# Long statements re-laid across the projection, attention and MLP phases of the hybrid HGRN2 / forgetting-attention block kernel

A Trainium2 kernel in raw Bass, reviewed for correctness before it was run.

## The reference

~~~python
import jax, jax.numpy as jnp
from jax import lax
import numpy as np
D_MODEL = 1024
BATCH = 1
SEQ = 2048
DEPTH = 1
MIX_WIDTH = D_MODEL
HGRN_WIDTH = D_MODEL // 2
HGRN_EXPAND = 128
HGRN_HEADS = HGRN_WIDTH // HGRN_EXPAND
HGRN_DV = HGRN_WIDTH // HGRN_HEADS
HGRN_CHUNK = 64
FOX_WIDTH = MIX_WIDTH - HGRN_WIDTH
FOX_HEAD_DIM = 64
FOX_HEADS = FOX_WIDTH // FOX_HEAD_DIM
Q_BLOCK = 128
D_FF = 4 * D_MODEL
NORM_EPS = 1e-6
SPLIT_SIZES = (HGRN_WIDTH, HGRN_WIDTH, HGRN_WIDTH, HGRN_WIDTH,
               FOX_WIDTH, FOX_WIDTH, FOX_WIDTH, FOX_HEADS)
IN_COLS = sum(SPLIT_SIZES)
SPLIT_POINTS = tuple(int(v) for v in np.cumsum(SPLIT_SIZES)[:-1])
kernel_name = "hymba_hgrn2_fox_hybrid"
def rms_norm(x, w):
    xf = x.astype(jnp.float32)
    y = xf * lax.rsqrt(jnp.mean(xf * xf, axis=-1, keepdims=True) + NORM_EPS)
    return (y * w.astype(jnp.float32)).astype(x.dtype)
def layer_lower_bounds(lower_bounds):
    p = jax.nn.softmax(lower_bounds.astype(jnp.float32), axis=0)
    c = jnp.cumsum(p, axis=0)
    return c - c[0:1]
def hgrn2_mixer(q, f_pre, i_in, g, lb, norm_w):
    B, S, _ = q.shape
    nc = S // HGRN_CHUNK
    f = lb + (1.0 - lb) * jax.nn.sigmoid(f_pre.astype(jnp.float32))
    log_f = jnp.log(f)
    k = 1.0 - f
    qf = q.astype(jnp.float32) * (HGRN_EXPAND ** -0.5)
    vf = i_in.astype(jnp.float32)
    def to_chunks(t, d):
        t = t.reshape(B, nc, HGRN_CHUNK, HGRN_HEADS, d)
        return jnp.transpose(t, (1, 0, 3, 2, 4))
    qc = to_chunks(qf, HGRN_EXPAND)
    kc = to_chunks(k, HGRN_EXPAND)
    vc = to_chunks(vf, HGRN_DV)
    lfc = to_chunks(log_f, HGRN_EXPAND)
    causal = jnp.tril(jnp.ones((HGRN_CHUNK, HGRN_CHUNK), dtype=bool))
    def step(state, inp):
        qb, kb, vb, lfb = inp
        b = jnp.cumsum(lfb, axis=2)
        inter = jnp.einsum('bhtk,bhkv->bhtv', qb * jnp.exp(b), state)
        diff = b[:, :, :, None, :] - b[:, :, None, :, :]
        decay = jnp.exp(jnp.where(causal[None, None, :, :, None], diff, -jnp.inf))
        a = jnp.einsum('bhtk,bhsk,bhtsk->bhts', qb, kb, decay)
        intra = jnp.einsum('bhts,bhsv->bhtv', a, vb)
        b_last = b[:, :, -1:, :]
        new_state = (jnp.exp(b_last[:, :, 0, :])[..., None] * state
                     + jnp.einsum('bhsk,bhsv->bhkv', kb * jnp.exp(b_last - b), vb))
        return new_state, inter + intra
    s0 = jnp.zeros((B, HGRN_HEADS, HGRN_EXPAND, HGRN_DV), jnp.float32)
    _, o = lax.scan(step, s0, (qc, kc, vc, lfc))
    o = jnp.transpose(o, (1, 0, 3, 2, 4)).reshape(B, S, HGRN_HEADS, HGRN_DV)
    o = rms_norm(o, norm_w)
    gate = jax.nn.silu(g.astype(jnp.float32)).reshape(B, S, HGRN_HEADS, HGRN_DV)
    return (o * gate).reshape(B, S, HGRN_WIDTH).astype(q.dtype)
def fox_mixer(q, k, v, f_logit, f_bias, q_norm_w, k_norm_w):
    B, S, _ = q.shape
    def heads(t):
        return jnp.transpose(t.reshape(B, S, FOX_HEADS, FOX_HEAD_DIM), (0, 2, 1, 3)).astype(jnp.float32)
    qh = rms_norm(heads(q), q_norm_w) * (FOX_HEAD_DIM ** -0.5)
    kh = rms_norm(heads(k), k_norm_w)
    vh = heads(v)
    log_f = jax.nn.log_sigmoid(f_logit.astype(jnp.float32) + f_bias.astype(jnp.float32))
    c = jnp.cumsum(jnp.transpose(log_f, (0, 2, 1)), axis=-1)
    kpos = jnp.arange(S)
    def block(bi):
        start = bi * Q_BLOCK
        qb = lax.dynamic_slice_in_dim(qh, start, Q_BLOCK, axis=2)
        cb = lax.dynamic_slice_in_dim(c, start, Q_BLOCK, axis=2)
        s = jnp.einsum('bhqd,bhkd->bhqk', qb, kh) + (cb[..., :, None] - c[..., None, :])
        qpos = start + jnp.arange(Q_BLOCK)
        mask = kpos[None, :] <= qpos[:, None]
        p = jax.nn.softmax(jnp.where(mask[None, None], s, -jnp.inf), axis=-1)
        return jnp.einsum('bhqk,bhkd->bhqd', p, vh)
    o = lax.map(block, jnp.arange(S // Q_BLOCK))
    o = jnp.transpose(o, (1, 0, 3, 2, 4)).reshape(B, S, FOX_WIDTH)
    return o.astype(q.dtype)
def setup_inputs(seed: int = 0) -> dict:
    key = jax.random.key(seed)
    ks = jax.random.split(key, 12)
    f32 = jnp.float32
    x = jax.random.normal(ks[0], (BATCH, SEQ, D_MODEL), f32)
    lower_bounds = 0.1 * jax.random.normal(ks[1], (DEPTH, HGRN_WIDTH), f32)
    norm1_w = 1.0 + 0.02 * jax.random.normal(ks[2], (DEPTH, D_MODEL), f32)
    w_in = jax.random.normal(ks[3], (DEPTH, D_MODEL, IN_COLS), f32) * D_MODEL ** -0.5
    fox_f_bias = jax.random.uniform(ks[4], (DEPTH, FOX_HEADS), f32, minval=0.0, maxval=3.0)
    q_norm_w = 1.0 + 0.02 * jax.random.normal(ks[5], (DEPTH, FOX_HEAD_DIM), f32)
    k_norm_w = 1.0 + 0.02 * jax.random.normal(ks[6], (DEPTH, FOX_HEAD_DIM), f32)
    hgrn_norm_w = 1.0 + 0.02 * jax.random.normal(ks[7], (DEPTH, HGRN_DV), f32)
    w_out = jax.random.normal(ks[8], (DEPTH, MIX_WIDTH, D_MODEL), f32) * MIX_WIDTH ** -0.5
    norm2_w = 1.0 + 0.02 * jax.random.normal(ks[9], (DEPTH, D_MODEL), f32)
    w_up = jax.random.normal(ks[10], (DEPTH, D_MODEL, D_FF), f32) * D_MODEL ** -0.5
    w_down = jax.random.normal(ks[11], (DEPTH, D_FF, D_MODEL), f32) * D_FF ** -0.5
    return {"x": x, "lower_bounds": lower_bounds, "norm1_w": norm1_w, "w_in": w_in,
            "fox_f_bias": fox_f_bias, "q_norm_w": q_norm_w, "k_norm_w": k_norm_w,
            "hgrn_norm_w": hgrn_norm_w, "w_out": w_out, "norm2_w": norm2_w,
            "w_up": w_up, "w_down": w_down}
def reference(x, lower_bounds, norm1_w, w_in, fox_f_bias, q_norm_w, k_norm_w,
              hgrn_norm_w, w_out, norm2_w, w_up, w_down):
    lbs = layer_lower_bounds(lower_bounds)
    for l in range(DEPTH):
        h = rms_norm(x, norm1_w[l])
        proj = jnp.einsum('bsd,dc->bsc', h, w_in[l])
        hq, hf, hi, hg, fq, fk, fv, ff = jnp.split(proj, SPLIT_POINTS, axis=-1)
        o_a = hgrn2_mixer(hq, hf, hi, hg, lbs[l], hgrn_norm_w[l])
        o_b = fox_mixer(fq, fk, fv, ff, fox_f_bias[l], q_norm_w[l], k_norm_w[l])
        mix = jnp.concatenate([o_a, o_b], axis=-1)
        x = x + jnp.einsum('bsc,cd->bsd', mix, w_out[l])
        h2 = rms_norm(x, norm2_w[l])
        u = jax.nn.relu(jnp.einsum('bsd,df->bsf', h2, w_up[l]))
        x = x + jnp.einsum('bsf,fd->bsd', u * u, w_down[l])
    return x
_drawn_inputs = setup_inputs
def setup_inputs(seed=0):
    import zlib
    import numpy as np
    out = dict(_drawn_inputs(seed))
    spreads = {}
    factors = {'q_norm_w': 8.0, 'k_norm_w': 8.0, 'hgrn_norm_w': 6.681, 'norm2_w': 3.372}
    for name, (base, spread) in spreads.items():
        noise = np.random.default_rng([zlib.crc32(name.encode()), seed]).standard_normal(out[name].shape)
        drawn = base * np.exp(spread * noise) if base else spread * noise
        out[name] = __import__('jax').numpy.asarray(drawn.astype(out[name].dtype))
    for name, factor in factors.items():
        out[name] = (out[name] * factor).astype(out[name].dtype)
    return out
~~~

## The kernel before

This version passed the check below.

Parts that the change does not touch are left out, as marked.

~~~python
from contextlib import ExitStack
import concourse.bass as bass
from concourse import mybir
F32 = mybir.dt.float32
F32R = mybir.dt.float32r
ALU = mybir.AluOpType
ACT = mybir.ActivationFunctionType
AX = mybir.AxisListType
P = 128
BANK = 512
S = 2048
DM = 1024
DT = DM // P
TT = S // P
HH = 4
FH = 8
FD = 64
DFF = 4 * DM
EPS = 1e-6
NT = 5
V_, FQ_, FK_, FV_, G_ = range(NT)
START = 1
class Ring:
# ... lines 24 to 27 left out
    def landed(self, n):
        return 16 * (n // self.slots + 1)
def wait_alone(eng, sem, value, passed):
    eng.wait_ge(sem, value)
    eng.sem_inc(passed, 1)
def place_under(nc, names, shapes):
    with ExitStack() as early:
        return [early.enter_context(nc.sbuf_tensor(name, shape, F32)) for name, shape in zip(names, shapes)]
# ... lines 36 to 39 left out
def constants(nc, ctx):
    def sb(name, shape, dt=F32):
        return ctx.enter_context(nc.sbuf_tensor(name, shape, dt))
# ... lines 43 to 54 left out
    for name in ("small_in", "pool_made", "act_made", "dve_made"):
        c[name] = ctx.enter_context(nc.semaphore("const_" + name))
# ... lines 57 to 63 left out
def pool_constants(nc, pool, c):
    nc.gpsimd.memset(c["ident"][:], 0.0).then_inc(c["pool_made"], 1)
    pool.wait_ge(c["pool_made"], 1)
    nc.gpsimd.affine_select(out=c["ident"][:], in_=c["ident"][:], compare_op=ALU.not_equal, fill=1.0,
# ... lines 68 to 76 left out
def dve_weights(nc, dve, c):
    made, work = c["dve_made"], c["lb_work"]
    dve.wait_ge(c["small_in"], 64)
    nc.vector.tensor_tensor(work[:, 0, :], c["lb"][:], c["lb"][:], ALU.subtract).then_inc(made, 1)
    nc.vector.tensor_scalar(c["qk_w"][:, 0, :], c["qk_w"][:, 0, :], -1.0, None, ALU.mult).then_inc(made, 1)
    nc.vector.tensor_scalar(c["qk_w"][:, 1, :], c["qk_w"][:, 1, :], float(FD) ** 0.5, None, ALU.mult).then_inc(made, 1)
    nc.vector.tensor_scalar(c["hgrn_w"][:], c["hgrn_w"][:], float(P) ** 0.5, None, ALU.mult).then_inc(made, 1)
def dve_lower_bounds(nc, dve, c):
    made, work = c["dve_made"], c["lb_work"]
    dve.wait_ge(c["act_made"], 1)
    nc.vector.reciprocal(work[:, 2, :], work[:, 1, :]).then_inc(made, 1)
    dve.wait_ge(made, 5)
    nc.vector.tensor_tensor(work[:, 0, :], work[:, 1, :], work[:, 2, :], ALU.mult).then_inc(made, 1)
    dve.wait_ge(made, 6)
    nc.vector.tensor_tensor(c["lb"][:], work[:, 0, :], work[:, 0, :], ALU.subtract).then_inc(made, 1)
    dve.wait_ge(made, 7)
    nc.vector.tensor_scalar(c["one_minus_lb"][:], c["lb"][:], -1.0, 1.0, ALU.mult, ALU.add).then_inc(made, 1)
    dve.wait_ge(made, 8)
def bcast(row, n):
    return bass.AP(tensor=row.tensor, offset=row.offset, ap=[[0, P], [1, n]])
def project(nc, ctx, c, inp, tok_out, ch_out, cum_out):
    NW = 16
    NRAW = 2
    CH = 7
    COLS = [1024, 2048, 2560, 3072, 1536, 0, 512]
    FF = 3584
    raw_ring, x_ring = Ring(NRAW), Ring(2)
    def sem(name):
        return ctx.enter_context(nc.semaphore("p_" + name))
    x_in = [sem(f"x_in{k}") for k in range(2)]
    raw_in = [sem(f"raw_in{k}") for k in range(NRAW)]
    stored = [sem(f"stored{k}") for k in range(4)]
    first_in = [sem(f"first_in{k}") for k in range(DT // 2)]
    w1_in, ff_in, squared, rstd_step, scaled, tp_ready = (sem(n) for n in ("w1_in", "ff_in", "squared", "rstd_step", "scaled", "tp_ready"))
    ht_hi_done, ht_lo_done, w_hi_done, w_lo_done, w_used = (sem(n) for n in ("ht_hi", "ht_lo", "w_hi", "w_lo", "w_used"))
    bias_in, ff_ready, gate_act, gate_dve, cum_stored = (sem(n) for n in ("bias_in", "ff_ready", "gate_act", "gate_dve", "cum_stored"))
    ffw_hi_done, ffw_lo_done, w1_scaled = sem("ffw_hi"), sem("ffw_lo"), sem("w1_scaled")
    acc_ready, banks_free, act_out, summed, qk_rstd, dve_step = (
        sem(n) for n in ("acc_ready", "banks_free", "act_out", "summed", "qk_rstd", "dve_step"))
    with ExitStack() as own:
        def sb(name, shape, dt=F32):
            return own.enter_context(nc.sbuf_tensor("p_" + name, shape, dt))
        ht_hi, ht_lo = sb("ht_hi", [P, DT, S], F32R), sb("ht_lo", [P, DT, S], F32R)
        w_hi = sb("w_hi", [P, NW, BANK], F32R)
        _, first_raw = place_under(nc, ["p_w_lo_low", "p_first_raw"], [[P, DT, BANK]] * 2)
        w_lo = sb("w_lo", [P, NW, BANK], F32R)
        raw = sb("raw", [P, NRAW, BANK])
        stage = sb("stage", [P, 4, BANK])
        xt = sb("xt", [P, 2, DM])
        w1 = sb("w1", [P, DM])
        work = sb("work", [P, BANK])
        ff_raw, ff_hi, ff_lo = sb("ff_raw", [P, DT, FH]), sb("ff_hi", [P, DT, FH], F32R), sb("ff_lo", [P, DT, FH], F32R)
        f_bias, one = sb("f_bias", [FH, 1]), sb("one", [FH, 1])
        gate = xt[0:FH].rearrange("h a b -> h (a b)")
        ss, rstd = sb("ss", [P, 2, 2]), sb("rstd", [P, 2])
        qss, qrs = sb("qss", [P, 2, FH]), sb("qrs", [P, 2, FH])
        acc = own.enter_context(nc.psum_tensor("p_acc", [P, 4, BANK], F32))
        tp = own.enter_context(nc.psum_tensor("p_tp", [P, 4, BANK], F32))
# ... lines 135 to 151 left out
        def _(sp):
            def load_x(t, slot):
                sp.dma_start(xt[:, slot, :], x_tiles[t]).then_inc(x_in[slot], 16)
            def load_piece(m):
                ch, d = divmod(m, DT)
                if m >= DT + NRAW:
                    sp.wait_ge(w_lo_done, m - NRAW + 1)
                sp.dma_start(raw[:, m % NRAW, :], w_in[:, d, COLS[ch]:COLS[ch] + BANK]).then_inc(raw_in[m % NRAW], 16)
            load_x(0, 0)
            for j in range(4):
                sp.sem_inc(stored[j], 16 * START)
            sp.dma_start(w1[:], bcast(inp["norm1_w"], DM)).then_inc(w1_in, 16)
            for k in range(DT // 2):
                sp.dma_start(first_raw[:, 2 * k:2 * k + 2, :],
                             w_in[:, 2 * k:2 * k + 2, COLS[0]:COLS[0] + BANK]).then_inc(first_in[k], 16)
                if k == 0:
                    load_x(1, 1)
            sp.dma_start(ff_raw[:], w_in[:, :, FF:FF + FH]).then_inc(ff_in, 16)
            load_small(nc, sp, c, inp)
            with nc.allow_non_contiguous_dma(reason="8 values"):
                sp.dma_start(f_bias[:], inp["fox_f_bias"].rearrange("l h -> h l")).then_inc(bias_in, 16)
            sp.wait_ge(tp_ready, 1)
            load_x(2, 0)
            for ch in range(CH):
                def body(i, j, last):
                    if ch == 0 and not (last and j >= 1):
                        sp.wait_ge(tp_ready, 4 * i + j + 2)
                        load_x(4 * i + j + 3, (j + 1) % 2)
                    for m in piece_beside(ch, i, j):
# ... lines 181 to 192 left out
                if ch == NT:
                    sp.wait_ge(gate_dve, 5)
                    sp.dma_start(cum_out, gate).then_inc(cum_stored, 16)
            for j in range(4):
                sp.wait_ge(stored[j], 16 * (START + 4 * CH))
            sp.wait_ge(cum_stored, 16)
        @block.gpsimd
        def _(pool):
            def tile_rstd(t, slot):
                pool.wait_ge(squared, 2 * t + 2)
                nc.gpsimd.tensor_tensor(rstd[:, slot:slot + 1], ss[:, slot, 0:1], ss[:, slot, 1:2],
                                        ALU.add).then_inc(rstd_step, 1)
                pool.wait_ge(rstd_step, 3 * t + 1)
                nc.gpsimd.tensor_tensor(rstd[:, slot:slot + 1], rstd[:, slot:slot + 1], c["eps_dm"][:],
# ... lines 207 to 221 left out
            for ch in range(CH):
                def body(i, j, last):
                    if ch == 0 and not (last and j >= 2):
                        tile_rstd(4 * i + j + 2, j % 2)
                    if ch in (FQ_, FK_):
                        n = 16 * (ch - 1) + 4 * i + j
                        pool.wait_ge(summed, n + 1)
                        nc.gpsimd.tensor_tensor(qrs[:, j % 2, :], qss[:, j % 2, :], c["eps_fd"][:],
                                                ALU.add).then_inc(qk_rstd, 1)
                        pool.wait_ge(qk_rstd, 2 * n + 1)
                        nc.gpsimd.tensor_tensor(qrs[:, j % 2, :], qrs[:, j % 2, :], c["neg_half"][:],
# ... lines 233 to 237 left out
        def _(act):
            def square_tile(i, j):
                act.wait_ge(x_in[j % 2], 16 * (2 * i + j // 2 + 1))
                for half in range(2):
                    act.wait_ge(squared, 2 * (4 * i + j) + half)
                    nc.scalar.activation(work[:], xt[:, j % 2, half * BANK:(half + 1) * BANK], ACT.Square,
                                         accum_out=ss[:, j % 2, half:half + 1]).then_inc(squared, 1)
            def tile_hi(t, slot):
                act.wait_ge(tp_ready, t + 1)
                nc.scalar.copy(ht_hi[:, :, bass.ds(t * P, P)], tpv[:, slot]).then_inc(ht_hi_done, 1)
            def cut_hi(m):
                if m < DT:
                    act.wait_ge(first_in[m // 2], 16)
                else:
                    act.wait_ge(raw_in[m % NRAW], raw_ring.landed(m - DT))
                if m >= NW:
                    ch, d = divmod(m - NW, DT)
                    if d == DT - 1:
                        act.wait_ge(acc_ready, 16 * (ch + 1))
                    else:
                        act.wait_ge(w_used, (DT - 1) * ch + d + 1)
                nc.scalar.copy(w_hi[:, m % NW, :], raw_piece(m)).then_inc(w_hi_done, 1)
            def log_sigmoid():
                act.wait_ge(gate_dve, 1)
                nc.scalar.activation(gate_ps, gate, ACT.Abs).then_inc(gate_act, 1)
                act.wait_ge(gate_act, 1)
                nc.scalar.activation(gate_ps, gate_ps, ACT.Exp, scale=-1.0).then_inc(gate_act, 1)
# ... lines 265 to 275 left out
            act_constants(nc, act, c)
            act.wait_ge(ff_in, 16)
            nc.scalar.copy(ff_hi[:], ff_raw[:]).then_inc(ffw_hi_done, 1)
            for ch in range(CH):
# ... lines 280 to 298 left out
        def _(dve):
            def scale_tile(t, slot):
                dve.wait_ge(rstd_step, 3 * t + 3)
                nc.vector.scalar_tensor_tensor(xt[:, slot, :], xt[:, slot, :], rstd[:, slot:slot + 1], w1[:],
                                               ALU.mult, ALU.mult).then_inc(scaled, 1)
            def tile_lo(t, slot):
                dve.wait_ge(ht_hi_done, t + 1)
                nc.vector.tensor_tensor(ht_lo[:, :, bass.ds(t * P, P)], tpv[:, slot],
                                        ht_hi[:, :, bass.ds(t * P, P)].bitcast(F32), ALU.subtract).then_inc(ht_lo_done, 1)
            def cut_lo(m):
                dve.wait_ge(w_hi_done, m + 1)
                nc.vector.tensor_tensor(w_lo[:, m, :], raw_piece(m), w_hi[:, m, :].bitcast(F32), ALU.subtract).then_inc(w_lo_done, 1)
            def gate_logits():
                dve.wait_ge(bias_in, 16)
                dve.wait_ge(ff_ready, 1)
                nc.vector.tensor_scalar(gate, gate_ps, f_bias[:, 0:1], None, ALU.add).then_inc(gate_dve, 1)
            def gate_sums():
                dve.wait_ge(gate_act, 3)
                nc.vector.tensor_scalar(gate, gate, 0.0, None, ALU.min).then_inc(gate_dve, 1)
                dve.wait_ge(gate_dve, 2)
                nc.vector.tensor_tensor(gate, gate, gate_ps, ALU.subtract).then_inc(gate_dve, 1)
                nc.vector.memset(one[:], 1.0).then_inc(gate_dve, 1)
                dve.wait_ge(gate_dve, 4)
                nc.vector.tensor_tensor_scan(gate, one[:, 0:1].broadcast_to([FH, S]), gate, 0.0, ALU.mult, ALU.add).then_inc(gate_dve, 1)
            dve.sem_inc(banks_free, 4)
            dve.wait_ge(w1_in, 16)
            nc.vector.tensor_scalar(w1[:], w1[:], float(DM) ** 0.5, None, ALU.mult).then_inc(w1_scaled, 1)
            dve.wait_ge(w1_scaled, 1)
            scale_tile(0, 0)
            for m in range(4):
                cut_lo(m)
            scale_tile(1, 1)
            tile_lo(0, 0)
            for m in range(4, DT):
                cut_lo(m)
            dve_weights(nc, dve, c)
            for ch in range(CH):
                def body(i, j, last):
                    n = 16 * ch + 4 * i + j
                    if ch == 0:
                        if not (last and j == 3):
                            tile_lo(4 * i + j + 1, (j + 1) % 2)
                        if not (last and j >= 2):
                            scale_tile(4 * i + j + 2, j % 2)
                    if ch == NT and isinstance(i, int) and i == 2 and j == 0:
# ... lines 344 to 349 left out
                    if ch in (FQ_, FK_):
                        k = n - 16 * FQ_
                        dve.wait_ge(act_out, k + 1)
                        nc.vector.tensor_reduce(qss[:, j % 2, :], work[:].rearrange("p (h e) -> p h e", h=FH),
                                                AX.X, ALU.add).then_inc(summed, 1)
                    dve.wait_ge(stored[j], 16 * (START + 4 * ch + i))
                    if ch in (V_, FV_):
                        nc.vector.tensor_copy(dst, src).then_inc(banks_free, 1)
                    elif ch in (FQ_, FK_):
                        heads = dst.rearrange("p (h e) -> p h e", h=FH)
                        nc.vector.tensor_tensor(heads, src.rearrange("p (h e) -> p h e", h=FH),
                                                c["qk_w"][:, ch - FQ_:ch - FQ_ + 1, :].broadcast_to([P, FH, FD]),
                                                ALU.mult).then_inc(dve_step, 1)
                        dve.wait_ge(dve_step, k + 1)
                        dve.wait_ge(qk_rstd, 2 * k + 2)
                        nc.vector.tensor_tensor(heads, heads, qrs[:, j % 2, :].unsqueeze(2).broadcast_to([P, FH, FD]),
                                                ALU.mult).then_inc(banks_free, 1)
                    elif ch == G_:
                        k = n - 32
                        dve.wait_ge(act_out, 32 + n - 16 * G_ + 1)
                        nc.vector.tensor_tensor(dst, src, work[:], ALU.mult).then_inc(dve_step, 1)
                        dve.wait_ge(dve_step, 32 + n - 16 * G_ + 1)
                        nc.vector.tensor_tensor(dst.rearrange("p (h e) -> p h e", h=HH),
                                                dst.rearrange("p (h e) -> p h e", h=HH),
                                                c["hgrn_w"][:].unsqueeze(1).broadcast_to([P, HH, P]),
                                                ALU.mult).then_inc(banks_free, 1)
                    elif ch == NT:
                        nc.vector.tensor_scalar(dst, src, float(P) ** -0.5, None, ALU.mult).then_inc(banks_free, 1)
                    else:
                        dve.wait_ge(act_out, 48 + n - 16 * (CH - 1) + 1)
                        nc.vector.tensor_scalar(dst, work[:], c["one_minus_lb"][:, bass.ds(i, 1)],
                                                c["lb"][:, bass.ds(i, 1)], ALU.mult, ALU.add).then_inc(banks_free, 1)
                each_group(dve, body)
        @block.tensor
        def _(pe):
            def transpose_tile(t, slot):
                pe.wait_ge(scaled, t + 1)
                for d in range(DT):
                    last = nc.tensor.transpose(tpv[:, slot, d, :], xt[:, slot, d * P:(d + 1) * P], c["ident"][:])
                last.then_inc(tp_ready, 1)
            pe.wait_ge(c["pool_made"], 2)
            transpose_tile(0, 0)
            def token_major(ch, first):
                for t in range(TT):
# ... lines 394 to 400 left out
                    for d in range(DT):
                        s = DT * (ch % 2) + d
                        if t == 0:
                            pe.wait_ge(w_lo_done, DT * ch + d + 1)
                        m = three_pass(nc, acc[:, t % 4, :], ht_hi[:, d, tok], ht_lo[:, d, tok], w_hi[:, s, :],
                                       w_lo[:, s, :], d == 0, d == DT - 1)
# ... lines 407 to 436 left out
LV = 7
UN = BANK // P
def recurrence(nc, ctx, c, tok_in, ch_in, mix_out):
    def sem(name):
        return ctx.enter_context(nc.semaphore("r_" + name))
# ... lines 442 to 448 left out
    with ExitStack() as own:
        def sb(name, shape, dt=F32):
            return own.enter_context(nc.sbuf_tensor("r_" + name, shape, dt))
        def ps(name, shape):
            return own.enter_context(nc.psum_tensor("r_" + name, shape, F32))
# ... lines 454 to 490 left out
        EXPONENTS = ((), (0, 1, 2, 3), (4, 5, 6), (7,), ())
# ... lines 492 to 771 left out
KB = S // P
QG = KB // 4
FAR = 2.0 ** 100
# ... lines 775 to 786 left out
S_RING, T_RING, LAG = 3, 4, 3
LO_AFTER = 1
S_ITEMS = sum(len(tile_parts(i)) for i in range(KB))
T_ITEMS = sum(4 * g + 4 for g in range(QG))
PREP = 3 * QG
RING = T_ITEMS + PREP + QG
# ... lines 793 to 851 left out
def attention(nc, ctx, c, tok_in, cum_in, mix_out):
    def sem(name):
        return ctx.enter_context(nc.semaphore("a_" + name))
# ... lines 855 to 862 left out
    with ExitStack() as own:
        def sb(name, shape, dt=F32):
            return own.enter_context(nc.sbuf_tensor("a_" + name, shape, dt))
        def ps(name, shape):
            return own.enter_context(nc.psum_tensor("a_" + name, shape, F32))
# ... lines 868 to 882 left out
        o_ps = ps("o", [P, BANK])
        def load(sp, h):
            for dst, group, done in ((kraw, FK_, k_in), (qraw, FQ_, q_in), (vraw, FV_, v_in)):
                sp.dma_start(dst[:], tok_in[group, :, :, bass.ds(h.n * FD, FD)].rearrange("t p e -> p t e")).then_inc(done, 16)
        def load_gate(sp, h):
            row = cum_in[bass.ds(h.n, 1), :].partition_broadcast(P)
            sp.dma_start(cb[:, h.slot:h.slot + 1, :], row).then_inc(cb_in[h.slot], 16)
        def cut_pair(eng, ops, raw, hi, lo, counter, count, done):
            ops.tensor_copy(hi, raw[:]).then_inc(counter, 1)
            eng.wait_ge(counter, count)
            ops.tensor_tensor(lo, raw[:], hi.bitcast(F32), ALU.subtract).then_inc(done, 1)
        def cut_k(eng, ops, counter, count):
            cut_pair(eng, ops, kraw, kcat[:, :, 0, :], kcat[:, :, 1, :], counter, count, k_cut)
        def cut_q(eng, ops, counter, count):
            ops.tensor_copy(qcat1[:, :, 1, :], qraw[:]).then_inc(q_cut, 1)
            cut_pair(eng, ops, qraw, qcat1[:, :, 0, :], qcat2[:, :, 0, :], counter, count, q_cut)
            ops.tensor_tensor(qcat2[:, :, 1, :], qraw[:], qcat1[:, :, 0, :].bitcast(F32), ALU.subtract).then_inc(q_cut, 1)
        def cut_v(eng, ops, h, counter, count):
            cut_pair(eng, ops, vraw, vcat[:, h.slot, :, 0:FD], vcat[:, h.slot, :, FD:P], counter, count, v_cut)
        def unit_places(h, u):
            part, quarter = u // QG, u % QG
            return (kcat, qcat1, qcat2)[part], (kst, q1, q2)[part][:, h.slot, quarter * BANK:(quarter + 1) * BANK], range(4 * quarter, 4 * quarter + 4)
        def unit_out(act, h, u, slot, ring):
            act.wait_ge(t_ready, ring + 1)
            nc.scalar.copy(unit_places(h, u)[1], t_ps[slot][:]).then_inc(u_out, 1)
        def unit_in(pe, h, u, slot):
            cat, _, tiles = unit_places(h, u)
            if u == 0:
                pe.wait_ge(k_cut, h.n + 1)
            elif u == QG:
                pe.wait_ge(q_cut, 3 * (h.n + 1))
            for k, t in enumerate(tiles):
                m = nc.tensor.matmul(t_ps[slot][:, k * P:(k + 1) * P], cat[:, t].rearrange("p two e -> p (two e)"), ident_r[:],
                                     start=True, stop=True)
            m.then_inc(t_ready, 1)
        first_head = Head(0, 0, 0)
        block = own.enter_context(nc.Block())
        class At:
            def __init__(self, h, order, before):
                first = before is None
                after = order is TAIL
                self.score = S_ITEMS * h.n
                self.block = 0 if first else T_ITEMS * h.n - KB
# ... lines 926 to 931 left out
        TAIL = with_lows(head_order(tail=True))
        FIRST, MIDDLE, LAST = (with_lows(order) for order in (head_order(first=True), head_order(), head_order(last=True)))
# ... lines 934 to 944 left out
        def last_item(i):
            return sum(len(tile_parts(k)) for k in range(i + 1))
        def queries(g, kb):
            return max(0, kb - 4 * g) * P
        def owner(h, before):
            return h.last() if before else h
        @block.sync
        def _(sp):
# ... lines 953 to 971 left out
            for n in range(2):
                sp.wait_ge(stored[n], 16 * (START + FH // 2))
        @block.gpsimd
        def _(pool):
# ... lines 976 to 1032 left out
        def _(dve):
            def run(h, order, at):
                ring = folds = s = 0
                for item in order:
# ... lines 1037 to 1056 left out
                    elif kind == "lo":
# ... lines 1058 to 1060 left out
                        nc.vector.tensor_tensor(pt_lo[:, n % 4, j0:], t_ps[(at.slot + unit) % T_RING][:, j0:],
                                                pt_hi[:, n % 4, j0:].bitcast(F32), ALU.subtract).then_inc(t_lo, 1)
                    elif kind == "fold":
                        _, before, g = item
# ... lines 1065 to 1071 left out
                        nc.vector.tensor_tensor(stage[:, o.slot, 4 * g:4 * g + 4, :],
                                                t_ps[slot][:, 0:4 * FD].rearrange("p (j e) -> p j e", e=FD),
                                                recip[:, g, :].unsqueeze(2).broadcast_to([P, 4, FD]), ALU.mult).then_inc(fin, 1)
                        ring, folds = ring + 1, folds + 1
            nc.vector.tensor_copy(ident_r[:], c["ident"][:]).then_inc(consts_done, 1)
            dve.wait_ge(k_in, 16)
            cut_k(dve, nc.vector, hi_done, 1)
# ... lines 1079 to 1081 left out
            nc.vector.tensor_copy(beyond_r[:], beyond[:]).then_inc(consts_done, 1)
            nc.vector.tensor_tensor(fold[:], c["ident"][:, 0:FD], c["ident"][:, FD:P], ALU.add).then_inc(consts_done, 1)
            dve.wait_ge(v_in, 16)
            cut_v(dve, nc.vector, first_head, hi_done, 3)
            each_head(dve, run)
        @block.tensor
        def _(pe):
            bank_read = {"block": t_lo, "prep": u_out, "fold": fin}
            def run(h, order, at):
                s = products = folds = blocks = 0
                units = list(at.recent)
                for item in order:
# ... lines 1094 to 1099 left out
                    if kind == "score":
                        _, i, part = item
                        at0, w = sum(tile_parts(i)[:part]), tile_parts(i)[part]
                        if not (order is FIRST and s < S_RING):
                            pe.wait_ge(scored, at.score + s + 1 - S_RING)
                        if s == 0:
                            pe.wait_ge(u_out, at.prep)
                        tile = slice(i * P, (i + 1) * P)
                        out, keys = s_ps[s % S_RING], kst[:, h.slot, at0:at0 + w]
                        nc.tensor.matmul(out[:, 0:w], q1[:, h.slot, tile], keys, start=True, stop=False)
                        if part == len(tile_parts(i)) - 1:
                            nc.tensor.matmul(out[:, w - P:w], ident_r[:], beyond_r[:], start=False, stop=False)
                        nc.tensor.matmul(out[:, 0:w], q2[:, h.slot, tile], keys, start=False, stop=True).then_inc(s_ready, 1)
                        s += 1
                    elif kind == "prep":
                        unit_in(pe, h.next(), item[1], slot)
                    elif kind == "block":
                        _, before, g, kb = item
                        if kb == 0:
                            pe.wait_ge(p_ready, KB * owner(h, before).n + 4 * g + 4)
                        for j in range(max(0, kb - 4 * g), 4):
                            m = nc.tensor.transpose(t_ps[slot][:, j * P:(j + 1) * P], p[:, g % 2, j, kb * P:(kb + 1) * P], c["ident"][:])
                        m.then_inc(t_ready, 1)
                        blocks += 1
                    elif kind == "product":
                        _, before, g, kb = item
                        o, j0 = owner(h, before), queries(g, kb)
                        place = (products - (0 if order is FIRST else LAG)) % 4
                        if kb == 0:
                            pe.wait_ge(v_cut, o.n + 1)
                            if not (order is FIRST and g == 0):
                                pe.wait_ge(o_copied, QG * o.n + g)
                        pe.wait_ge(t_lo, at.product + products + 1)
                        for part in (pt_hi, pt_lo):
                            m = nc.tensor.matmul(o_ps[:, j0:], vcat[:, o.slot, kb, :], part[:, place, j0:],
                                                 start=kb == 0 and part is pt_hi, stop=kb == 4 * g + 3 and part is pt_lo)
                        m.then_inc(pv_done, 1)
                        products += 1
                    elif kind == "fold":
                        _, before, g = item
                        pe.wait_ge(o_copied, QG * owner(h, before).n + g + 1)
                        for j in range(4):
                            m = nc.tensor.matmul(t_ps[slot][:, j * FD:(j + 1) * FD], ot[:, j * P:(j + 1) * P], fold[:],
# ... lines 1143 to 1151 left out
HT = TT // 2
FC = DFF // BANK
FT = BANK // P
CW = DM // BANK
def mix_and_mlp(nc, ctx, c, inp, mix_in, out):
    NRAW = 4
    PIECES = FC * 16
    OUTS = CW * DT
    ADDS = CW * HT * (1 + FC)
    UPS, DOWNS = 8 * FC, CW * HT * FC
    def sem(name):
        return ctx.enter_context(nc.semaphore("m_" + name))
# ... lines 1164 to 1173 left out
    with ExitStack() as own:
        def sb(name, shape, dt=F32):
            return own.enter_context(nc.sbuf_tensor("m_" + name, shape, dt))
# ... lines 1177 to 1190 left out
        up_ps = own.enter_context(nc.psum_tensor("m_up", [P, 4, BANK], F32))
        down_ps = own.enter_context(nc.psum_tensor("m_down", [P, 4, BANK], F32))
# ... lines 1193 to 1211 left out
        def _(sp):
            def load_piece(m, src, r):
                if not (isinstance(m, int) and m < NRAW):
                    sp.wait_ge(w_lo_done, m - NRAW + 1)
                sp.dma_start(raw[:, r, :], src).then_inc(raw_in[r], 16)
            def load_w_out(n):
# ... lines 1218 to 1263 left out
        def _(pool):
# ... lines 1265 to 1275 left out
            for half in range(2):
                base = PIECES * half
                for t in range(HT):
                    tile_rstd(HT * half + t)
                pool.wait_ge(w_lo_done, base + DT)
                def chunk(f, last):
                    for k in range(8):
                        pool.wait_ge(relu_done, UPS * half + 8 * f + k + 1)
                        nc.gpsimd.tensor_tensor(relu[:, k % 2, :], relu[:, k % 2, :], relu[:, k % 2, :], ALU.mult).then_inc(sq_done, 1)
                        cut_lo(base + 8 + 16 * f + k, 8 + k, k % NRAW)
                    for d in range(0 if last else DT):
# ... lines 1287 to 1289 left out
        def _(act):
            def cut_hi(s, r, uses):
                act.wait_ge(raw_in[r], 16 * uses)
                nc.scalar.copy(w_hi[:, s, :], raw[:, r, :]).then_inc(w_hi_done, 1)
            def cut_out_hi(half, m):
                act.wait_ge(out_in[m // 4], 16 * (half + 1))
                nc.scalar.copy(w_hi[:, m, :], raw_out(m)).then_inc(out_hi_done, 1)
            def square_tile(half, t):
                n = HT * half + t
                act.wait_ge(added, ADDS * half + 2 * t + 2)
                if n >= 2:
                    act.wait_ge(rstd_step, 3 * (n - 2) + 1)
                for k in range(2):
                    act.wait_ge(squared, 2 * n + k)
                    nc.scalar.activation(relu[:, 0, :], acc[:, t, k * BANK:(k + 1) * BANK], ACT.Square,
                                         accum_out=ss[:, t % 2, k:k + 1]).then_inc(squared, 1)
            def mix_hi(half, t):
                n = HT * half + t
# ... lines 1308 to 1314 left out
            for half in range(2):
# ... lines 1316 to 1338 left out
                def chunk(f, last):
                    for k in range(8):
# ... lines 1341 to 1344 left out
                        if isinstance(f, int) and f == 0 and k == 0:
                            act.wait_ge(squared, 2 * HT * (half + 1))
                        nc.scalar.activation(relu[:, k % 2, :], up_ps[:, k % 4, :], ACT.Relu).then_inc(relu_done, 1)
                        if k == 0:
                            act.wait_ge(down_ready, DOWNS * half + 16 * f)
                        cut_hi(8 + k, k % NRAW, uses + 2 + 4 * f + k // NRAW + 1)
                        act.wait_ge(sq_done, n + 1)
                        nc.scalar.copy(u_hi[:, k % 4, k // 4 * BANK:(k // 4 + 1) * BANK], relu[:, k % 2, :]).then_inc(u_hi_done, 1)
                    if not (last and half):
                        act.wait_ge(up_ready, UPS * half + 8 * f + 8)
                        for d in range(DT):
                            if last:
                                cut_out_hi(1, d)
                            else:
                                cut_hi(d, d % NRAW, uses + 4 + 4 * f + d // NRAW + 1)
                each_chunk(act, chunk)
        @block.vector
        def _(dve):
            def mix_lo(half, t):
                dve.wait_ge(mt_hi_done, HT * half + t + 1)
                nc.vector.tensor_tensor(mt_lo[:, t % 2], mtp, mt_hi[:, t % 2].bitcast(F32), ALU.subtract).then_inc(mt_lo_done, 1)
            def cut_out_lo(half, m):
                dve.wait_ge(out_hi_done, OUTS * half + m + 1)
                nc.vector.tensor_tensor(w_lo[:, m, :], raw_out(m), w_hi[:, m, :].bitcast(F32), ALU.subtract).then_inc(out_lo_done, 1)
            def cut_up_lo(half, d):
                dve.wait_ge(w_hi_done, PIECES * half + d + 1)
                nc.vector.tensor_tensor(w_lo[:, d, :], raw[:, d % NRAW, :], w_hi[:, d, :].bitcast(F32), ALU.subtract).then_inc(w_lo_done, 1)
            def norm_lo(half, t):
                dve.wait_ge(ht_hi_done, HT * half + t + 1)
                tok = slice(t * P, (t + 1) * P)
                nc.vector.tensor_tensor(ht_lo[:, :, tok], htp, ht_hi[:, :, tok].bitcast(F32), ALU.subtract).then_inc(ht_lo_done, 1)
            def add(t, k, bank):
                cols = acc[:, t, k * BANK:(k + 1) * BANK]
                nc.vector.tensor_tensor(cols, cols, bank, ALU.add).then_inc(added, 1)
            def scale_tile(half, t):
                n = HT * half + t
                dve.wait_ge(rstd_step, 3 * n + 3)
                dve.wait_ge(h_t, n)
                nc.vector.scalar_tensor_tensor(h2[:], acc[:, t, :], rstd[:, t % 2:t % 2 + 1], w2[:],
                                               ALU.mult, ALU.mult).then_inc(scaled, 1)
            for half in range(2):
                mix_lo(half, 0)
                for m in range(8 * half, OUTS):
                    if m == OUTS - 4:
                        mix_lo(half, 1)
                    cut_out_lo(half, m)
                if half == 0:
                    dve.wait_ge(w2_in, 16)
                    nc.vector.tensor_scalar(w2[:], w2[:], float(DM) ** 0.5, None, ALU.mult).then_inc(w2_scaled, 1)
                    dve.wait_ge(w2_scaled, 1)
                dve.wait_ge(out_lo_done, OUTS * (half + 1))
                for t in range(HT):
                    if 1 <= t < HT - 1:
                        mix_lo(half, t + 1)
                    if t == HT - 1:
                        if half:
                            dve.wait_ge(w_lo_done, PIECES)
                        for d in range(DT // 2):
                            cut_up_lo(half, d)
# ... lines 1404 to 1414 left out
                def chunk(f, last):
                    for k in range(8):
                        dve.wait_ge(u_hi_done, UPS * half + 8 * f + k + 1)
                        tok = slice(k // 4 * BANK, (k // 4 + 1) * BANK)
                        nc.vector.tensor_tensor(u_lo[:, k % 4, tok], relu[:, k % 2, :], u_hi[:, k % 4, tok].bitcast(F32),
                                                ALU.subtract).then_inc(u_lo_done, 1)
                    for t in range(HT):
                        for k in range(CW):
# ... lines 1423 to 1430 left out
        def _(pe):
# ... lines 1432 to 1440 left out
            def turn_norm(half, t):
                n = HT * half + t
                pe.wait_ge(scaled, n + 1)
                pe.wait_ge(ht_lo_done, n)
                turn(h2[:], htp).then_inc(h_t, 1)
# ... lines 1446 to 1500 left out
def build(nc, inp, out):
    with ExitStack() as ctx:
        c = constants(nc, ctx)
        tok = nc.dram_tensor("tok_major", (NT, TT, P, BANK), F32, kind="Internal").ap()
        chan = nc.dram_tensor("chan_major", (2, HH, P, S), F32, kind="Internal").ap()
        cum = nc.dram_tensor("cum_gates", (FH, S), F32, kind="Internal").ap()
        mix = nc.dram_tensor("mixed", (TT, P, DM), F32, kind="Internal").ap()
# ... lines 1508 to 1511 left out
_INS = ["x", "lower_bounds", "norm1_w", "w_in", "fox_f_bias", "q_norm_w", "k_norm_w", "hgrn_norm_w", "w_out",
        "norm2_w", "w_up", "w_down"]
def kernel(**inputs):
# ... lines 1515 to 1519 left out
    for name in _INS:
        a = _np.ascontiguousarray(inputs[name])
        arrays[f"in_{name}"] = a
        args[name] = nc.dram_tensor(f"in_{name}", a.shape, mybir.dt.from_np(a.dtype), kind="ExternalInput").ap()
    out = nc.dram_tensor("out_0", (1, S, DM), F32, kind="ExternalOutput").ap()
# ... lines 1525 to 1528 left out
~~~

## The change

The edit brings overlong statements in three phases of the kernel to a uniform width. It covers the semaphore declarations and the gate prefix scan in `project`, the `unit_places` helper and the probability-block transposes in `attention`, and the low-part weight cut in `mix_and_mlp`. `unit_places` now names its two selected tensors, `cat` and `transposed`, before it returns them. The emitted instruction streams, semaphores and buffers are meant to stay as they were.

~~~diff
--- before.py
+++ after.py
@@ -106,9 +106,10 @@
     x_in = [sem(f"x_in{k}") for k in range(2)]
     raw_in = [sem(f"raw_in{k}") for k in range(NRAW)]
     stored = [sem(f"stored{k}") for k in range(4)]
     first_in = [sem(f"first_in{k}") for k in range(DT // 2)]
-    w1_in, ff_in, squared, rstd_step, scaled, tp_ready = (sem(n) for n in ("w1_in", "ff_in", "squared", "rstd_step", "scaled", "tp_ready"))
+    w1_in, ff_in, squared, rstd_step, scaled, tp_ready = (
+        sem(n) for n in ("w1_in", "ff_in", "squared", "rstd_step", "scaled", "tp_ready"))
     ht_hi_done, ht_lo_done, w_hi_done, w_lo_done, w_used = (sem(n) for n in ("ht_hi", "ht_lo", "w_hi", "w_lo", "w_used"))
     bias_in, ff_ready, gate_act, gate_dve, cum_stored = (sem(n) for n in ("bias_in", "ff_ready", "gate_act", "gate_dve", "cum_stored"))
     ffw_hi_done, ffw_lo_done, w1_scaled = sem("ffw_hi"), sem("ffw_lo"), sem("w1_scaled")
     acc_ready, banks_free, act_out, summed, qk_rstd, dve_step = (
@@ -318,9 +319,10 @@
                 dve.wait_ge(gate_dve, 2)
                 nc.vector.tensor_tensor(gate, gate, gate_ps, ALU.subtract).then_inc(gate_dve, 1)
                 nc.vector.memset(one[:], 1.0).then_inc(gate_dve, 1)
                 dve.wait_ge(gate_dve, 4)
-                nc.vector.tensor_tensor_scan(gate, one[:, 0:1].broadcast_to([FH, S]), gate, 0.0, ALU.mult, ALU.add).then_inc(gate_dve, 1)
+                nc.vector.tensor_tensor_scan(gate, one[:, 0:1].broadcast_to([FH, S]), gate, 0.0, ALU.mult,
+                                            ALU.add).then_inc(gate_dve, 1)
             dve.sem_inc(banks_free, 4)
             dve.wait_ge(w1_in, 16)
             nc.vector.tensor_scalar(w1[:], w1[:], float(DM) ** 0.5, None, ALU.mult).then_inc(w1_scaled, 1)
             dve.wait_ge(w1_scaled, 1)
@@ -900,9 +902,10 @@
         def cut_v(eng, ops, h, counter, count):
             cut_pair(eng, ops, vraw, vcat[:, h.slot, :, 0:FD], vcat[:, h.slot, :, FD:P], counter, count, v_cut)
         def unit_places(h, u):
             part, quarter = u // QG, u % QG
-            return (kcat, qcat1, qcat2)[part], (kst, q1, q2)[part][:, h.slot, quarter * BANK:(quarter + 1) * BANK], range(4 * quarter, 4 * quarter + 4)
+            cat, transposed = (kcat, qcat1, qcat2)[part], (kst, q1, q2)[part]
+            return cat, transposed[:, h.slot, quarter * BANK:(quarter + 1) * BANK], range(4 * quarter, 4 * quarter + 4)
         def unit_out(act, h, u, slot, ring):
             act.wait_ge(t_ready, ring + 1)
             nc.scalar.copy(unit_places(h, u)[1], t_ps[slot][:]).then_inc(u_out, 1)
         def unit_in(pe, h, u, slot):
@@ -1117,9 +1120,10 @@
                         _, before, g, kb = item
                         if kb == 0:
                             pe.wait_ge(p_ready, KB * owner(h, before).n + 4 * g + 4)
                         for j in range(max(0, kb - 4 * g), 4):
-                            m = nc.tensor.transpose(t_ps[slot][:, j * P:(j + 1) * P], p[:, g % 2, j, kb * P:(kb + 1) * P], c["ident"][:])
+                            m = nc.tensor.transpose(t_ps[slot][:, j * P:(j + 1) * P],
+                                                    p[:, g % 2, j, kb * P:(kb + 1) * P], c["ident"][:])
                         m.then_inc(t_ready, 1)
                         blocks += 1
                     elif kind == "product":
                         _, before, g, kb = item
@@ -1367,9 +1371,10 @@
                 dve.wait_ge(out_hi_done, OUTS * half + m + 1)
                 nc.vector.tensor_tensor(w_lo[:, m, :], raw_out(m), w_hi[:, m, :].bitcast(F32), ALU.subtract).then_inc(out_lo_done, 1)
             def cut_up_lo(half, d):
                 dve.wait_ge(w_hi_done, PIECES * half + d + 1)
-                nc.vector.tensor_tensor(w_lo[:, d, :], raw[:, d % NRAW, :], w_hi[:, d, :].bitcast(F32), ALU.subtract).then_inc(w_lo_done, 1)
+                nc.vector.tensor_tensor(w_lo[:, d, :], raw[:, d % NRAW, :], w_hi[:, d, :].bitcast(F32),
+                                        ALU.subtract).then_inc(w_lo_done, 1)
             def norm_lo(half, t):
                 dve.wait_ge(ht_hi_done, HT * half + t + 1)
                 tok = slice(t * P, (t + 1) * P)
                 nc.vector.tensor_tensor(ht_lo[:, :, tok], htp, ht_hi[:, :, tok].bitcast(F32), ALU.subtract).then_inc(ht_lo_done, 1)
~~~

## The check

The check is the build for the chip, then a run in the instruction-level simulator with its race detector on. The run must end, and the outputs must be finite and agree with the reference within bounds. The ways it can end:

A. it passes
B. a data race: two accesses to the same memory (SBUF, PSUM or DRAM) that nothing orders, a PSUM bank conflict among them
C. a semaphore race: a wait that different increments can meet, or an increment or clear that is not ordered with a wait and can change what the wait sees
D. deadlock or hang: instructions wait on each other for ever, whether the build finds the cycle, the simulator stops, or the run times out
E. NaN or inf turns up in an output or on the way
F. wrong values: finite, but they differ from the reference by more than the check allows
G. a read of memory that was never written or still holds another tile's data, or an access out of bounds
H. the build refuses the kernel: no space, an operand or instruction that the hardware rules do not allow, or a check of the builder such as low-precision accumulation
I. the chip stops the program with an error

## The review, before the run

The version before passed, so the question is whether any of the five hunks changes an emitted instruction, operand, semaphore or allocation order.

**`unit_places` (attention).** This is the only hunk that changes expressions rather than line breaks.
- The old return indexed `(kcat, qcat1, qcat2)[part]` and `(kst, q1, q2)[part][:, h.slot, ...]`. The new one binds both selections first and slices `transposed[:, h.slot, quarter * BANK:(quarter + 1) * BANK]`.
- With QG = 16 // 4 = 4, u runs over 0..11. Then `part` is 0..2 and `quarter` is 0..3. The slice ends at most at 4 * 512 = 2048, and the tile range is 4q..4q+3, at most tile 15.
- For u = 5 both forms give `qcat1`, `q1[:, h.slot, 512:1024]` and tiles 4..7.
- The returned tuple still has three elements in the same order. `unit_out` takes `[1]`, the transposed destination. `unit_in` unpacks `cat, _, tiles`.
- `cat` and `transposed` are locals of the helper, so neither rebinds a name of the enclosing function. The callee's `cat` and the one in `unit_in` are separate.
- `h.slot` is used once per call, as before, so a symbolic slot creates no extra expression.
- The waits around it are untouched: `k_cut` at h.n + 1, `q_cut` at 3 * (h.n + 1), and `t_ready` before the ScalarE copy. `cut_q` still makes three `q_cut` increments per head.

**Transposes in the "block" branch (attention, PE).**
- Output `t_ps[slot][:, j * P:(j + 1) * P]`, input `p[:, g % 2, j, kb * P:(kb + 1) * P]` and identity are in the same positions.
- The assignment to `m` stays in the `for j` loop. `m.then_inc(t_ready, 1)` stays outside it, so there is one increment per block and not up to four.
- The loop starts at `max(0, kb - 4 * g)`, and kb is at most 4g + 3, so `m` is always bound.
- The columns not written lie below j0 = `queries(g, kb)`. The visible low-part reader starts at `j0:`, so no unwritten PSUM column becomes readable.
- Ring items per head are 40 + 12 + 4 = 56, a multiple of T_RING = 4. The slot rotation is unchanged.

**Gate scan (project, VectorE).**
- The arguments remain `gate`, the broadcast `one`, `gate`, 0.0, `ALU.mult`, `ALU.add`. Only the last one moves to a new line.
- `then_inc(gate_dve, 1)` still hangs on the scan. The increments are logits 1, min 2, subtract and memset 3 and 4, scan 5.
- `dve.wait_ge(gate_dve, 4)` needs both the subtract and the memset, whatever their order. The store waits for 5. These counts close.

**Semaphores (project).** The generator yields the same six names in the same order into the same six targets. Creation order and total count do not move, so nothing new can run out or be swapped.

**`cut_up_lo` (MLP, VectorE).**
- Destination `w_lo[:, d, :]`, minuend `raw[:, d % NRAW, :]`, subtrahend `w_hi[:, d, :].bitcast(F32)` and `ALU.subtract` are the same.
- Its wait `PIECES * half + d + 1` (PIECES = 128) and its increment of `w_lo_done` are intact.
- `load_piece` still holds the reuse of a raw slot until `w_lo_done` reaches m - 3.

**Syntax.** Every continuation is inside an open parenthesis, and each closing `).then_inc(...)` stays with its call. All the allocations shown have explicit names, so the extra source lines do not rename a buffer.

**Numerics, space and legality.** No dtype, tile shape, pool or accumulate flag is touched. There is no new SBUF or PSUM allocation, and no instruction is added or removed. A read-before-write would need a moved wait or a changed slice, and there is neither.

**Least trusted place:** `unit_places`, because a swapped tuple there would name the wrong operand. Working u = 0, 5 and 11 through both forms gives identical operands: `kcat`/`kst` quarter 0, `qcat1`/`q1` quarter 1, and `qcat2`/`q2` quarter 3.

Chances: A 97%, B 0.6%, C 0.4%, D 0.4%, E 0.2%, F 0.6%, G 0.2%, H 0.5%, I 0.1%.

Forecast: A

## The result

The version passed the check.

## Which parts matter

Each of these was run through the same check:

- the change without its part at lines 110 to 110 (from `w1_in, ff_in, squared, rstd_step, scaled, tp_ready = (sem(n) for n in `) of the kernel before: passed the check
- the change without its part at lines 322 to 322 (from `nc.vector.tensor_tensor_scan(gate, one[:, 0:1].broadcast_to([FH, S]), `) of the kernel before: passed the check
- the change without its part at lines 1371 to 1371 (from `nc.vector.tensor_tensor(w_lo[:, d, :], raw[:, d % NRAW, :], w_hi[:, d,`) of the kernel before: passed the check

## Why

The version passed because the five hunks leave every emitted operand, wait and increment as it was. The version before passed the same check.

**`unit_places`.** This is the only hunk that changes an expression and not only its line breaks. The new line `cat, transposed = (kcat, qcat1, qcat2)[part], (kst, q1, q2)[part]` makes the same two selections. The return still slices `transposed[:, h.slot, quarter * BANK:(quarter + 1) * BANK]`.
- For u = 11, `part` is 2 and `quarter` is 3. Both forms give `qcat2`, `q2[:, h.slot, 1536:2048]` and tiles 12 to 15.
- The tuple order matters to two callers. `unit_out` takes `[1]` as its copy destination, and `unit_in` unpacks `cat, _, tiles`. Swapping the first two elements would make `unit_out` name a whole cut tensor as its copy destination (not run).
- The choice of local names matters too. Had the new line rebound `kst`, Python would treat `kst` as local to the helper and reading it on the right would raise an error (not run). `cat` and `transposed` collide with nothing in the helper.

**Transposes in the "block" branch.** The assignment to `m` stays inside `for j in range(max(0, kb - 4 * g), 4):`, and `m.then_inc(t_ready, 1)` stays after it.
- That is one increment per ring item, which is what `act.wait_ge(t_ready, ring + 1)` counts on. Moving the increment into the loop would add up to four per block, so a later wait on `t_ready` could pass before its bank was written (not run).
- The written columns are the same as before. With g = 1 and kb = 6, j runs over 2 and 3, so columns 256 to 511 are written. `queries(g, kb)` gives 256, which the "product" branch uses as its `j0`. The low-part subtraction also starts at a `j0`, whose assignment is in lines left out.

**Gate scan.** The scan keeps its `.then_inc(gate_dve, 1)`. The increments are the logits (1), the minimum (2), the subtraction and the memset (3 and 4 together) and the scan (5). Losing the last would leave the count at 4. SyncE would then stop at `sp.wait_ge(gate_dve, 5)` for ever (not run).

**`cut_up_lo`.** It keeps its three operands, `ALU.subtract` and its increment of `w_lo_done`. GpSimd waits with `pool.wait_ge(w_lo_done, base + DT)`, and SyncE holds raw slots with `sp.wait_ge(w_lo_done, m - NRAW + 1)`. Without the increment those waits would fall short (not run).

**Semaphore declarations.** Six names still unpack into six targets in the same order.

**What the runs settle.** Taking out the hunk at line 110, 322 or 1371 also passed, so none of those three is needed for the pass. The `unit_places` and transpose hunks have no run of their own. The whole version passing shows no harm from them that the check can see, and that they emit the same operands rests on reading them. Passing with and without a hunk does not by itself prove identical instruction streams. No run shown here compares timing.

## On a chip

The change adds no new chip risk as far as the code shows, because it emits the same operands, waits and increments. A simulator pass still leaves numerics on silicon open: the Trainium skill's page on ScalarE activation LUTs reports `exp` off by up to 165 ULP as measured on trn2 over inputs in [1, 2), this kernel uses `ACT.Exp`, and nothing shown says whether the simulator models that error.

## The review in hindsight

The review was right. What decided it was sorting the hunks by whether they change an expression or only its layout, which left `unit_places` as "the only hunk that changes expressions rather than line breaks". It then worked that one out for u = 0, 5 and 11 and followed the tuple into both callers.

It also checked a place where re-wrapping Python can change meaning: the assignment to `m` inside the loop and the increment outside it. Its counts hold: 40 + 12 + 4 = 56 ring items per head, five increments of `gate_dve`, and 128 for `PIECES`. No real flaw stands out.

## What to carry to other kernels

In a layout-only change, first separate hunks that move line breaks from hunks that introduce names or reorder expressions, and work the second kind through with numbers at every caller. For re-wrapped calls, check that each completion increment stays on its own instruction and at its own loop level, and that operand order is kept. A hunk whose removal also passes is not needed for the pass, but that alone does not prove the emitted instructions are equal.
